# A change to a kernel

A Trainium2 kernel in Tile. Each change is traced through the code before it is run; then its result is given, and at the end why.

## The inputs

From the reference program:

~~~python
D_MODEL = 1024
BATCH = 1
SEQ = 256
DEPTH = 2
GRID_W = 64
CTX_LEN = 256
A_WIDTH = 512
A_GROUPS = 4
CHUNK = 128
MLA_HEADS = 8
QK_NOPE = 64
QK_ROPE = 32
V_DIM = 64
Q_RANK = 256
KV_RANK = 128
ROPE_BASE = 10000.0
Q_BLOCK = 128
C_WIDTH = 512
C_BLOCKS = 8
C_BLOCK_W = C_WIDTH // C_BLOCKS
CONV_W = 4
CONV_LEFT = 2
LRU_C = 8.0
N_BRANCH = 3
BRANCH_W = 512
OFF_AU = 0
OFF_AV = OFF_AU + A_WIDTH
OFF_CQ = OFF_AV + A_WIDTH
OFF_CKV = OFF_CQ + Q_RANK
OFF_KR = OFF_CKV + KV_RANK
OFF_CX = OFF_KR + QK_ROPE
OFF_CG = OFF_CX + C_WIDTH
OFF_GATE = OFF_CG + C_WIDTH
N_IN = OFF_GATE + N_BRANCH * D_MODEL
N_EXPERTS = 16
N_GROUPS = 4
EXPERTS_PER_GROUP = N_EXPERTS // N_GROUPS
TOP_K = 2
D_EXPERT = 512
ROUTED_SCALE = 2.5
EPS = 1e-6
kernel_name = 'hybrid_gated_mixer_moe_trunk'
~~~

The reference program's inputs, by name, type and shape:

~~~text
x: float32 [1, 256, 1024]
c: float32 [1, 1024]
ctx: float32 [1, 256, 1024]
c_ctx: float32 [1024]
w_ada: float32 [2, 1024, 6144]
b_ada: float32 [2, 6144]
w_in: float32 [2, 1024, 5536]
a_ln_g: float32 [2, 512]
a_ln_b: float32 [2, 512]
w_s: float32 [2, 4, 128, 128]
b_s: float32 [2, 4, 128]
q_norm_g: float32 [2, 256]
w_uq: float32 [2, 256, 768]
kv_norm_g: float32 [2, 128]
w_ukv: float32 [2, 128, 1024]
conv_w: float32 [2, 4, 512]
conv_b: float32 [2, 512]
w_r: float32 [2, 2, 8, 64, 64]
b_r: float32 [2, 2, 512]
w_i: float32 [2, 2, 8, 64, 64]
b_i: float32 [2, 2, 512]
lru_lambda: float32 [2, 2, 512]
w_br: float32 [2, 3, 512, 1024]
w_o: float32 [2, 1024, 1024]
ln1_g: float32 [2, 1024]
ln1_b: float32 [2, 1024]
w_router: float32 [1024, 16]
router_bias: float32 [16]
w_gate: float32 [2, 16, 1024, 512]
w_up: float32 [2, 16, 1024, 512]
w_down: float32 [2, 16, 512, 1024]
ln2_g: float32 [2, 1024]
ln2_b: float32 [2, 1024]
~~~

## The kernel

This version passes the check below. Parts that the changes do not touch are left out, as marked.

~~~python
import math
from contextlib import ExitStack
import numpy as np
import concourse.bass as bass
import concourse.tile as tile
from concourse import mybir
from concourse.bass import ds
import concourse._compat as _compat
def _quiet(msg, *args, **kwargs):
    pass
_compat.warn_once_per_call_stack = _quiet
_compat.log.warn_once_per_call_stack = _quiet
# ... lines 13 to 16 left out
F = mybir.dt.float32
FR = mybir.dt.float32r
# ... lines 19 to 24 left out
ET = mybir.EngineType
# ... lines 26 to 28 left out
NL = 2
EPS = 1e-6
ALPHA = (2.0 * NL) ** 0.25
# ... lines 32 to 53 left out
def build(tc, I, out, dbg=None):
    nc = tc.nc
    with ExitStack() as ctx:
        _body(ctx, tc, nc, I, out, dbg or {})
def _body(ctx, tc, nc, I, out, dbg):
    P = ctx.enter_context(tc.tile_pool(name="P", bufs=1))
    PG = ctx.enter_context(tc.tile_pool(name="PG", bufs=NPG))
    XP = ctx.enter_context(tc.tile_pool(name="XP", bufs=8))
    PS = ctx.enter_context(tc.tile_pool(name="PS", bufs=4, space=PSUM))
    DR = ctx.enter_context(tc.tile_pool(name="DR", bufs=1, space=DRAM))
    ctx.enter_context(tc.manual_schedule())
    pe, act, dve, pool, sp = nc.tensor, nc.scalar, nc.vector, nc.gpsimd, nc.sync
    def dump(name, src):
        if name in dbg:
            pool.dma_start(dbg[name], src)
    def acc():
        return PS.tile([128, 512], F, tag="acc", name="acc", bufs=4)
    def sd():
        return PS.tile([128, 512], F, tag="sd", name="sd", bufs=4)
    def page(dt=F):
        return PG.tile([128, 2048], dt, tag="pg", name="pg")
    def xtile():
        return XP.tile([128, 512], F, tag="x", name="x")
# ... lines 77 to 84 stand in the diff
    dve.memset(ones, 1.0)
    mhalf = P.tile([128, 8], F, name="mhalf")
    dve.memset(mhalf, -0.5)
    cond = P.tile([128, 8, 32], F, name="cond")
    dve.memset(cond, 0.0)
    craw = P.tile([128, 8, 2], F, name="craw")
    act.dma_start(craw, I["cond"])
    act.activation(cond[:, :, 0:2], craw, AF.Silu)
    wrt = P.tile([128, 8, 16], F, name="wrt")
    rbias = P.tile([128, 16], F, name="rbias")
    rope = P.tile([128, 256], F, name="rope")
    ramp = P.tile([128, 2, 16], F, name="ramp")
    pool.iota(ramp[:, 0], pattern=[[-1, 16]], base=16, channel_multiplier=0,
              allow_small_or_imprecise_dtypes=True)
    pool.iota(ramp[:, 1], pattern=[[32, 16]], base=0, channel_multiplier=0,
              allow_small_or_imprecise_dtypes=True)
    low = P.tile([128, 4, 4], F, name="low")
    pool.memset(low, 0.0)
# ... lines 103 to 148 stand in the diff
        for a, s in enumerate(srcs):
            dve.bn_stats(st[:, a, :], s)
        mv = P.tile([128, 4], F, tag="mv", name="mv", bufs=4)
        dve.bn_aggr(mv[:, 0:2], st)
        pool.tensor_scalar(mv[:, 2:3], mv[:, 1:2], EPS, None, op0=ALU.add)
        pool.tensor_tensor(mv[:, 2:3], mv[:, 2:3], mhalf[:, 0:1], op=ALU.pow)
# ... lines 155 to 172 stand in the diff
        return raw[:, 2 * (p % 2):2 * (p % 2) + 2, :]
    def load_page(key, src):
        streams[key] = []
        for a in range(src.shape[-1] // 2048):
            t = page()
            sp.dma_start(t, src[:, 2048 * a:2048 * a + 2048])
            streams[key].append(t)
    orders, lates, loaded = [], [], [0] * NL
    for l in range(NL):
        ada = [("ada", l, i, h) for i in range(2, 5) for h in range(2)]
        late = [("ada", l, 5, h) for h in range(2)]
        if l + 1 < NL:
            ada += late
            ada += [("ada", l + 1, 1, h) for h in range(2)]
            late = [("ada", l + 1, 0, h) for h in range(2)]
        else:
            ada, late = ada + late, []
        o = []
        for ch, n in zip(HEADS[l], ADAS[l]):
            o += [("in", ch)] + [ada.pop(0) for _ in range(n)]
        for kb in range(3):
            o += [("in", CH_G + 2 * kb)]
            if ada:
                o += [ada.pop(0)]
            o += [("br", kb, 0)]
            if ada:
                o += [ada.pop(0)]
            o += [("in", CH_G + 2 * kb + 1), ("br", kb, 1)]
            if kb < 2 and ada:
                o += [ada.pop(0)]
        assert not ada
        o += [("wo", 0), ("wo", 1)]
        orders.append(o)
        lates.append(late)
    def load_next(l):
# ... lines 208 to 211 left out
        if o[0] == "ada":
            load_page(o, I["wada"][o[1], 2 * o[2] + o[3]])
        else:
            src = I[{"in": "win", "br": "wbr", "wo": "wo"}[o[0]]][l, o[1]]
            load_page((l,) + o, src if o[0] != "br" else src[:, 2048 * o[2]:2048 * o[2] + 2048])
        return True
    def load_cols(l):
        cols = P.tile([128, NCOL], F, tag="cols", name="cols")
        pool.dma_start(cols, I["cols"][l])
        lc = P.tile([128, 6, 8], F, tag="lc", name="lc")
# ... lines 222 to 243 left out
    def h_pages():
        for n in ("hi", "lo"):
            H[n] = [page(FR).rearrange("p (k t) -> p k t", k=4) for _ in range(2)]
    for l in range(NL):
        first = l == 0
        tiles = (0, 1, 2, 3) if first else (2, 3)
        T = len(tiles)
        CAP = 512 if first else 256
# ... lines 252 to 258 stand in the diff
        if first:
            h_pages()
        hhi, hlo = H["hi"], H["lo"]
        aux = {}
        def fetch(nm):
            for n in (range(6) if nm == "b" else (6,)):
                aux[n] = k2("aux")
                pool.dma_start(aux[n], I["aux"][l, :, n * 512:(n + 1) * 512])
        def k2(name="k2", dt=F):
            return K2.tile([128, 512], dt, tag="k2", name=name)
        def w_uq(k, h):
            return aux[2 * k + h // 4][:, (h % 4) * 128:(h % 4) * 128 + 128]
        def split(raw, tiles=None):
            hi, lo = tiles or [WP.tile([128, 2, 512], FR, tag="w" + nm, name="w" + nm) for nm in ("hi", "lo")]
            act.activation(hi, raw, AF.Copy)
            dve.tensor_tensor(lo, raw, hi.bitcast(F), op=ALU.subtract)
# ... lines 275 to 283 left out
        def h_tok(k, i, s=None):
            s = s or slice(128 * i, 128 * i + 128)
            return hhi[k // 4][:, k % 4, s], hlo[k // 4][:, k % 4, s]
        def in_units(ch, idx, evac, channel_major=False, width=lambda i: slice(0, 512)):
            us = []
            state = {}
            for p in range(4):
                def prep(p=p):
                    state[p] = presplit.pop((l, ch, p), None) or split(in_raw(l, ch, p))
                def mm(p=p):
                    hi, lo = state.pop(p)
                    if p == 0:
                        state["ps"] = [acc() for _ in idx]
                    for n, i in enumerate(idx):
                        ps = state["ps"][n]
                        for kk in range(2):
                            k = 2 * p + kk
                            if channel_major:
                                s = slice(128 * i, 128 * i + 128)
# ... lines 303 to 308 left out
                us.append(Unit(prep, mm))
            return us
        ysplit = {}
        def br_units(kb, n, evac):
            us = []
            state = {}
            for p in range(2):
                def prep(p=p):
                    raw = streams[l, "br", kb, n][0].rearrange("p (k c) -> p k c", k=4)
                    state[p] = split(raw[:, 2 * p:2 * p + 2, :])
                def mm(p=p):
                    need(ORDERS[l][kb])
                    hi, lo = state.pop(p)
                    if p == 0:
                        state["ps"] = [acc() for _ in tiles]
                    for a, i in enumerate(tiles):
                        ps = state["ps"][a]
                        s = slice(128 * a, 128 * a + 128)
                        for kk in range(2):
                            k = 2 * p + kk
                            yh, yl = ysplit[ORDERS[l][kb]][k]
                            mm3(ps, (yh[:, s], yl[:, s]), (hi[:, kk, :], lo[:, kk, :]), k == 0, k == 3)
                        if p == 1:
                            evac(a, i, ps)
# ... lines 333 to 345 stand in the diff
        credit = {}
        def step(g):
            try:
                next(g[1])
# ... lines 350 to 365 left out
        qs = slice(0, 512) if first else slice(256, 512)
        cx, cg = {}, {}
        def ev_cx(n, i, ps):
            cx[i] = k2("cx")
            act.activation(cx[i], ps, AF.Copy)
# ... lines 371 to 373 left out
        def gen_c():
            xc = {}
            for c in range(4):
# ... lines 377 to 381 left out
                for k, o, i in ((0, slice(2, 256), slice(0, 254)), (1, slice(1, 256), slice(0, 255)),
                                (3, slice(0, 255), slice(1, 256))):
# ... lines 384 to 387 left out
            for d in range(2):
                for cc in ((0, 1, 2, 3),):
                    A, G, S = {}, {}, {}
                    for c in cc:
                        q = 4 * d + c
                        pr, pi = sd(), sd()
                        pe.matmul(pr, wbd[2 * d][:, 128 * c:128 * c + 128], xc[c], start=True, stop=True)
                        pe.matmul(pi, wbd[2 * d + 1][:, 128 * c:128 * c + 128], xc[c], start=True, stop=True)
                        S[c], G[c], A[c] = k2("S"), k2("G"), k2("A")
                        act.activation(S[c], pr, AF.Tanh, scale=0.5, bias=lc[:, 4, q:q + 1])
                        act.activation(G[c], pi, AF.Tanh, scale=0.5, bias=lc[:, 5, q:q + 1])
                        act.activation(A[c], S[c], AF.Exp, scale=lc[:, 3, q:q + 1], bias=lc[:, 3, q:q + 1])
# ... lines 400 to 402 left out
                        dve.tensor_tensor(a2, A[c], A[c], op=ALU.mult)
# ... lines 404 to 407 left out
                    for c in cc:
                        dve.tensor_tensor(G[c], G[c], S[c], op=ALU.mult)
                        if d == 0:
                            dve.tensor_tensor_scan(S[c], A[c], G[c], 0.0, op0=ALU.mult, op1=ALU.add)
                            rec[c] = S[c]
                        else:
                            dve.tensor_tensor_scan(S[c][:, 255::-1], A[c][:, 255::-1], G[c][:, 255::-1], 0.0,
# ... lines 415 to 437 left out
        def gen_a():
            gb, bb = k2("lnb"), k2("lnb")
# ... lines 440 to 457 left out
            for g in range(4):
                pt = sd()
# ... lines 460 to 471 left out
        ms = P.tile([128, 4, 2], F, tag="ms", name="ms")
# ... lines 473 to 477 left out
        def gen_b():
# ... lines 479 to 503 left out
            for b in range(2):
                pt = sd()
# ... lines 506 to 510 left out
            pt = sd()
# ... lines 512 to 516 left out
            pt = sd()
# ... lines 518 to 550 left out
            def scores(h):
                sm = P.tile([128, 2, 4], F, tag="sm", name="sm", bufs=2)
                bank = {}
# ... lines 554 to 562 left out
                mt = slice(0, 4) if first else slice(2, 4)
# ... lines 564 to 578 left out
            def ptrans(h):
                for n, g in enumerate(groups):
                    pt = sd()
                    for b in range(4):
                        s = slice(128 * b, 128 * b + 128)
                        pe.transpose(pt[:, s], Pr[h, g][:, s], ident)
                    PT[h, g] = k2("PT")
                    if n == 2:
                        act.activation(PT[h, g], pt, AF.Copy)
                    else:
                        dve.tensor_copy(PT[h, g], pt)
            ysplit[YB] = []
            def pv(hp):
                po = sd()
                for g in groups:
                    for a, i in enumerate(g):
                        nk = 4 if i >= 2 else 2
                        oc = 128 * (i if first else i - 2)
                        for b in range(nk):
                            for hh in range(2):
                                h = 2 * hp + hh
                                pb = 2 * a + b
                                pe.matmul(po[64 * hh:64 * hh + 64, oc:oc + 128], V[b][:, 64 * h:64 * h + 64],
                                          PT[h, g][:, 128 * pb:128 * pb + 128], start=b == 0, stop=b == nk - 1,
                                          skip_group_check=True)
                hi, lo = k2("yhi", FR), k2("ylo", FR)
                act.activation(hi[:, :NT], po[:, :NT], AF.Copy)
                dve.tensor_tensor(lo[:, :NT], po[:, :NT], hi[:, :NT].bitcast(F), op=ALU.subtract)
                ysplit[YB].append((hi, lo))
# ... lines 608 to 641 left out
        def gen_wo():
            for n in range(2):
                for k in range(8):
                    raw = streams[l, "wo", n][k // 4].rearrange("p (k c) -> p k c", k=4)[:, k % 4]
                    hi, lo = k2("wohi", FR), k2("wolo", FR)
                    act.activation(hi, raw, AF.Copy)
                    dve.tensor_tensor(lo, raw, hi.bitcast(F), op=ALU.subtract)
                    wosp[n, k] = (hi, lo)
# ... lines 650 to 660 stand in the diff
               CH_C0: (ev_c0, False, range(4), c0w),
               CH_AU: (ev_au, False, tiles), CH_AV: (ev_av, False, tiles)}
        units = []
        starts, fetches, ends = {}, {}, {}
        for o in orders[l]:
# ... lines 666 to 669 left out
            elif o[0] == "in":
                kb, n = divmod(o[1] - CH_G, 2)
                units += in_units(o[1], list(tiles), ev_gate)
                if (kb, n) == (2, 1):
                    starts[len(units)] = [("wo", gen_wo(), (("wo", 0), ("wo", 1)), 4)]
            elif o[0] == "br":
                units += br_units(o[1], o[2], ev_br(o[1], o[2]))
            elif o[0] == "ada":
                units.append(ada_unit(o[1:]))
        for n, (nm, g, y, chs) in enumerate((("c", gen_c, YC, (CH_CX, CH_CG)), ("b", gen_b, YB, (CH_C0,)),
                                             ("a", gen_a, YA, (CH_AU, CH_AV)))):
            at = max(ends[ch] for ch in chs) + STARTS[l][n]
            starts.setdefault(at, []).append((nm, g(), (y,), RATE[l][n]))
            if n:
                fetches.setdefault(max(at - FETCH[l][n - 1], 1 if not first else 3), []).append(nm)
        n0, ahead = 0, 0
        if first:
            stctx = ExitStack()
# ... lines 688 to 698 stand in the diff
                cxp.append(page())
                sp.dma_start(cxp[h], I["win"][0, CH_CX, :, 2048 * h:2048 * h + 2048])
# ... lines 701 to 708 stand in the diff
                    k = 4 * h + kk
                    hf[kk] = ST.tile([128, 512], F, tag="hf", name="hf", bufs=4)
                    dve.tensor_scalar(hf[kk][:, 0:256], xT[h][:, kk, 0:256], modc[:, 1, 1, k:k + 1],
                                      modc[:, 0, 1, k:k + 1], op0=ALU.mult, op1=ALU.add)
                    act.activation(hf[kk][:, 256:512], xT[h][:, kk, 256:512], AF.Identity,
                                   scale=modc[:, 1, 0, k:k + 1], bias=modc[:, 0, 0, k:k + 1])
                for kk in q:
                    act.activation(hhi[h][:, kk, :], hf[kk], AF.Copy)
                    dve.tensor_tensor(hlo[h][:, kk, :], hf[kk], hhi[h][:, kk, :].bitcast(F), op=ALU.subtract)
# ... lines 718 to 730 left out
            pool.dma_start(rope, I["rope"])
            pool.dma_start(wrt, I["wrt"])
            pool.dma_start(rbias, row_bc(I["rbias"], 0, 16))
# ... lines 734 to 736 left out
        K2 = mixctx.enter_context(tc.tile_pool(name=f"K2_{l}", bufs=K2N[l], reuse_waits="tile"))
        wbd = []
        for n in range(4):
            t = k2("wbd")
            pool.dma_start(t, I["wbd"][l, :, n * 512:(n + 1) * 512])
            wbd.append(t)
# ... lines 743 to 747 left out
        for n, un in enumerate(units):
            if n < n0:
                continue
            for nm in fetches.get(n, ()):
                fetch(nm)
            gens.extend(starts.get(n, ()))
            while ahead < min(n + 3, len(units)) and (ahead <= n + 1 or units[n + 1].free):
# ... lines 755 to 761 stand in the diff
        flo = [page(FR).rearrange("p (i c) -> p i c", i=2) for _ in range(T // 2)]
        lg = PS.tile([128, 512], F, tag="sd", name="lg", bufs=4)
        mT = {}
        def m_trans(i):
            mT[i] = []
            for h in range(2):
                pt = sd()
                for c in range(4):
                    pe.transpose(pt[:, 128 * c:128 * c + 128], M[i, h][:, 128 * c:128 * c + 128], ident)
                hi, lo = k2("mhi", FR), k2("mlo", FR)
                act.activation(hi, pt, AF.Copy, scale=0.5)
                dve.scalar_tensor_tensor(lo, pt, 0.5, hi.bitcast(F), op0=ALU.mult, op1=ALU.subtract)
                mT[i].append((hi, lo))
            if first:
# ... lines 776 to 782 stand in the diff
        ytile = {}
        def o_mm(i):
            ytile[i] = []
            for n in range(2):
                need(("wo", n))
                ps = acc()
                for k in range(8):
                    s = slice(128 * (k % 4), 128 * (k % 4) + 128)
                    hi, lo = mT[i][k // 4]
                    mm3(ps, (hi[:, s], lo[:, s]), wosp[n, k], k == 0, k == 7)
                ytile[i].append(ps)
        def ln1(a, i):
            m = 1 if i < 2 else 0
            for n in range(2):
                t = k2("t")
                dve.tensor_tensor(t, ytile[i][n], bc[m, "g1", n], op=ALU.mult)
                dve.scalar_tensor_tensor(X[i][n], X[i][n], ALPHA, t, op0=ALU.mult, op1=ALU.add)
            mv = norm_stats(X[i], None, K2)
            neg_mu_rstd(mv)
            for n in range(2):
                act.activation(X[i][n], X[i][n], AF.Identity, scale=mv[:, 2:3], bias=mv[:, 3:4])
# ... lines 804 to 810 stand in the diff
                dve.tensor_tensor(fr[:, n], fr[:, n], bc[m, "B", n], op=ALU.add)
                act.activation(fhi[a // 2][:, a % 2, 512 * n:512 * n + 512], fr[:, n], AF.Copy)
        def fsplit(a, i):
            for n in range(2):
                s = slice(512 * n, 512 * n + 512)
                dve.tensor_tensor(flo[a // 2][:, a % 2, s], fraw[i][:, n], fhi[a // 2][:, a % 2, s].bitcast(F),
                                  op=ALU.subtract)
        late = []
        def route(a, i):
            m = 1 if i < 2 else 0
            fT = []
            for n in range(2):
                pt = sd()
                for c in range(4):
                    pe.transpose(pt[:, 128 * c:128 * c + 128], X[i][n][:, 128 * c:128 * c + 128], ident)
                t = k2("fT")
                for c in range(4):
                    k, cs = 4 * n + c, slice(128 * c, 128 * c + 128)
                    if n == 0 or a < T - 1:
                        act.activation(t[:, cs], pt[:, cs], AF.Identity, scale=modc[:, 1, m, k:k + 1],
                                       bias=modc[:, 0, m, k:k + 1])
                    else:
                        dve.tensor_scalar(t[:, cs], pt[:, cs], modc[:, 1, m, k:k + 1], modc[:, 0, m, k:k + 1],
                                          op0=ALU.mult, op1=ALU.add)
                fT.append(t)
            for k in range(8):
                pe.matmul(lg[:, 16 * a:16 * a + 16], fT[k // 4][:, 128 * (k % 4):128 * (k % 4) + 128], wrt[:, k, :],
                          start=k == 0, stop=k == 7, skip_group_check=True)
        m_trans(tiles[0])
        for a, i in enumerate(tiles):
# ... lines 841 to 851 left out
            if a == T - 2:
                for o in lates[l]:
                    load_page(o, I["wada"][o[1], 2 * o[2] + o[3]])
                    late.append(ada_unit(o[1:]))
# ... lines 856 to 865 left out
        def R(n):
            return rt[:, n, :W16].rearrange("p (t e) -> p t e", e=16)
        def Rg(n, w=4):
            return rt[:, n, :W16].rearrange("p (t g e) -> p t g e", t=T, g=4)
        s_, sel, m1, m2, t0, t1 = R(0), R(1), R(2), R(3), R(4), R(5)
        rx = k2("rx")
        rs = P.tile([128, 4, 4, 4], F, tag="rs", name="rs")
        act.activation(s_, lg[:, :W16].rearrange("p (t e) -> p t e", e=16), AF.Tanh, scale=0.5)
        dve.scalar_tensor_tensor(sel, s_, 0.5, rbias[:, None, :].to_broadcast([128, T, 16]), op0=ALU.mult, op1=ALU.add)
        def pairs(dst, src, op):
            dve.tensor_tensor(dst[:, :, 0:3], src[:, :, 0:1].to_broadcast([128, 4 * T, 3]), src[:, :, 1:4], op=op)
            dve.tensor_tensor(dst[:, :, 3:5], src[:, :, 1:2].to_broadcast([128, 4 * T, 2]), src[:, :, 3:1:-1], op=op)
            dve.tensor_tensor(dst[:, :, 5], src[:, :, 2], src[:, :, 3], op=op)
        sg4 = rt[:, 1, :W16].rearrange("p (q e) -> p q e", e=4)
        sums = rt[:, 4:6, :].rearrange("p a b -> p (a b)")[:, 0:24 * T].rearrange("p (q k) -> p q k", k=6)
# ... lines 881 to 894 left out
        dve.tensor_tensor(ahead_[1], ahead_[1], low[:, None, :, :].to_broadcast(wide), op=ALU.mult)
        dve.tensor_tensor(ahead_[0], ahead_[0], ahead_[1], op=ALU.add)
        rk = rt[:, 6, :W16].rearrange("p (q e) -> p q e", e=4)
        dve.tensor_reduce(rk, ahead_[0], axis=AX.X, op=ALU.add)
        mb = P.tile([128, 4, 16], BF, tag="mb", name="mb")
        mb4 = mb[:, :T].rearrange("p t (g e) -> p (t g) e", e=4)
        dve.scalar_tensor_tensor(mb4, rk, 1.5, gm.rearrange("p t g -> p (t g)")[:, :, None].to_broadcast([128, 4 * T, 4]),
                                 op0=ALU.is_lt, op1=ALU.mult)
        NC = 24
        cls = P.tile([128, 4, NC], BF, tag="cls", name="cls")
# ... lines 905 to 909 left out
        pc = sd()
        for a in range(T):
            pe.matmul(pc[:, 128:128 + NC], ones, cls[:, a, :], start=a == 0, stop=a == T - 1, skip_group_check=True)
        for a in range(T):
            for b in range(a + 1):
                pe.matmul(pc[:, NC * a:NC * a + NC], tri if b == a else ones, cls[:, b, :], start=b == 0, stop=b == a,
                          skip_group_check=True)
        n6 = P.tile([128, NC], F, tag="n6", name="n6")
        p6 = P.tile([128, NC], F, tag="p6", name="p6")
        one = P.tile([128, NC], F, tag="one", name="one")
        dve.memset(one, 1.0)
        dve.tensor_copy(n6, pc[:, 128:128 + NC])
        dve.tensor_tensor_scan(p6, one, n6, 0.0, op0=ALU.mult, op1=ALU.add)
        dve.tensor_tensor(p6, p6, n6, op=ALU.subtract)
        place = rt[:, 4:6, :].rearrange("p a b -> p (a b)")[:, 0:T * NC].rearrange("p (t c) -> p t c", c=NC)
        dve.tensor_tensor(place, pc[:, :T * NC].rearrange("p (t c) -> p t c", c=NC),
                          p6[:, None, :].to_broadcast([128, T, NC]), op=ALU.add)
        dve.tensor_tensor(place, place, cls[:, :T], op=ALU.mult)
        pos = P.tile([128, 4], F, tag="pos", name="pos")
# ... lines 929 to 932 left out
        PB = moe.enter_context(tc.tile_pool(name=f"PB_{l}", bufs=NPB, reuse_waits="tile"))
        xg_ctx = ExitStack()
        W2 = xg_ctx.enter_context(tc.tile_pool(name=f"W2_{l}", bufs=2, reuse_waits="tile"))
        XG = xg_ctx.enter_context(tc.tile_pool(name=f"XG_{l}", bufs=1, reuse_waits="tile"))
# ... lines 937 to 939 left out
        ring = [(e, nm, h) for e in ORDER for nm, h in (("wg", 0), ("wu", 0), ("wg", 1), ("wu", 1), ("wd", 0), ("wd", 1))]
# ... lines 941 to 945 left out
        def feed(upto):
            while fed[0] < min(upto, len(ring)):
                n = fed[0]
                e, nm, h = ring[n]
                t = pbpage() if kinds[n % NPAGE] == "pb" else page()
                sp.dma_start(t, I[nm][l, e, :, 2048 * h:2048 * h + 2048])
                streams[l, nm, e, h] = t
                fed[0] += 1
        oh = pbpage(FR)[:, :T * CAP].rearrange("p (a c) -> p a c", c=CAP)
        feed(len(early))
        xs_ = [W2.tile([128, 8, 128], F, tag="xs", name="xs") for _ in range(2)]
        xo = W2.tile([128, 8, 128], F, tag="xo", name="xo", bufs=1)
# ... lines 958 to 960 left out
        pool.memset(XgT[:, :, CAP:], 0.0)
        for a in range(T):
            dve.tensor_scalar(oh[:, a, :], io, pos[:, a:a + 1], None, op0=ALU.is_equal)
        gb = []
# ... lines 965 to 971 stand in the diff
        RR = (CAP - M0) // 64
        n4, p4 = n6.rearrange("p (g k) -> p g k", k=6), p6.rearrange("p (g k) -> p g k", k=6)
        cnt = W2.tile([128, 8, 16], F, name="cnt", bufs=1)
        tot, nA, a0, b0_ = (cnt[:, n].rearrange("p (g e) -> p g e", e=4) for n in range(4))
# ... lines 976 to 979 left out
        dve.tensor_tensor(nA[:, :, 0], p4[:, :, 3], p4[:, :, 0], op=ALU.subtract)
# ... lines 981 to 986 left out
        ci = W2.tile([1, 2 + 3 * 10, 16], I32, name="ci", bufs=1)
        cf = xs_[0].rearrange("p a b -> p (a b)")[0:1, 0:640].rearrange("p (n b e) -> p n b e", n=4, b=10)
        for b, (r0, Mb) in enumerate(blocks):
# ... lines 990 to 992 left out
        dve.tensor_tensor(cf[:, 2, :NB], cnt[0:1, 2, None, :].to_broadcast(wide), cf[:, 0, :NB], op=ALU.add)
        dve.tensor_scalar(ci[:, 22:22 + NB], cf[:, 2, :NB], float(CAP), None, op0=ALU.min)
        dve.tensor_tensor(cf[:, 0, :NB], cnt[0:1, 1, None, :].to_broadcast(wide), cf[:, 0, :NB], op=ALU.subtract)
        dve.scalar_tensor_tensor(ci[:, 2:2 + NB], cf[:, 0, :NB], 0.0, cf[:, 1, :NB], op0=ALU.max, op1=ALU.min)
        dve.tensor_scalar(cf[:, 3, :NB], cf[:, 0, :NB], 0.0, None, op0=ALU.min)
        dve.tensor_tensor(cf[:, 3, :NB], cnt[0:1, 3, None, :].to_broadcast(wide), cf[:, 3, :NB], op=ALU.subtract)
        dve.tensor_scalar(ci[:, 12:12 + NB], cf[:, 3, :NB], float(CAP), None, op0=ALU.min)
        dve.tensor_copy(ci[:, 0], cnt[0:1, 0])
        for k in range(8):
            ps = acc()
            s = slice(128 * k, 128 * k + 128)
# ... lines 1004 to 1006 left out
            act.activation(XgT[:, k, 0:CAP], ps[:, :CAP], AF.Copy)
        wt = P.tile([128, 2, 4], F, tag="wt", name="wt")
        yif = P.tile([128, 2, 4], F, tag="yif", name="yif")
        yii = P.tile([128, 2, 4], U32, tag="yii", name="yii")
        cmp = W2.tile([128, 16, 8], F, name="cmp", bufs=1)
        def rows():
            dve.tensor_scalar(s_, s_, 0.5, 0.5, op0=ALU.mult, op1=ALU.add)
            rk = rt[:, 6, :W16].rearrange("p (t e) -> p t e", e=16)
            for c, m in ((0, m1), (1, m2)):
                dve.scalar_tensor_tensor(m, rk, float(c), mb[:, :T], op0=ALU.is_equal, op1=ALU.mult)
# ... lines 1017 to 1024 left out
            dve.tensor_tensor(cmp[:, :, :RR], cnt[:, 4, :, None].to_broadcast([128, 16, RR]),
                              ramp[:, 1, None, :RR].to_broadcast([128, 16, RR]), op=ALU.is_gt)
            dve.tensor_reduce(cnt[:, 4], cmp[:, :, :RR], axis=AX.X, op=ALU.add)
            dve.tensor_tensor_scan(cnt[:, 5], one[:, 0:16], cnt[:, 4], 0.0, op0=ALU.mult, op1=ALU.add)
            dve.tensor_tensor(cnt[:, 5], cnt[:, 5], cnt[:, 4], op=ALU.subtract)
# ... lines 1030 to 1032 left out
            dve.scalar_tensor_tensor(cnt[:, 7], cnt[:, 5], float(M0), cnt[:, 6], op0=ALU.subtract, op1=ALU.subtract)
            dve.tensor_tensor(cnt[:, 4], cnt[:, 1], cnt[:, 2], op=ALU.add)
            dve.tensor_tensor(cnt[:, 4], cnt[:, 4], cnt[:, 3], op=ALU.subtract)
# ... lines 1036 to 1039 left out
            dve.tensor_tensor(sel, sel, cnt[:, 4, None, :].to_broadcast([128, T, 16]), op=ALU.mult)
# ... lines 1041 to 1082 left out
        def up(e, b, ks):
# ... lines 1084 to 1087 left out
            N = 1024 // ng
            for k in ks:
                for j in range(ng):
                    w = wg if j < ng // 2 else wu
                    c = (j % (ng // 2)) * N
                    pe.matmul(gu[Mb * j:Mb * j + Mb, :N], xv[:, k, 0:Mb], w[k // 4][:, k % 4, c:c + N],
                              start=k == 0, stop=k == 7, skip_group_check=True)
        def gate(e, b):
            gu, hh = bufs_of(e, b)[0:2]
            N = 8 * blocks[b][1]
            act.activation(hh[:, :N], gu[0:64, :N], AF.Silu)
            dve.tensor_tensor(hh[:, :N], hh[:, :N], gu[64:128, :N], op=ALU.mult)
        def turn(e, b):
            _, hh, pt, _, hT, _ = bufs_of(e, b)
            w = 4 * blocks[b][1]
            o = 64 if b else 0
            for c in range(w // 64):
                pe.transpose(pt[:, 64 * c:64 * c + 64], hh[:, 128 * c:128 * c + 128], ident[o:o + 64, o:o + 64])
            act.activation(hT[:, :w], pt[:, :w], AF.Copy)
        def down(e, b):
            r0, Mb = blocks[b]
            ng = 128 // Mb
            N = 1024 // ng
            _, _, _, yp, hT, y = bufs_of(e, b)
            wd = [streams[l, "wd", e, h].rearrange("p (k c) -> p k c", k=2) for h in range(2)]
            hT3 = hT.rearrange("p (a b) -> p a b", b=64)
            for f in range(4):
# ... lines 1115 to 1119 left out
                for j in range(ng):
                    pe.matmul(yp[Mb * j:Mb * j + Mb, :N], lt, wd[f // 2][:, f % 2, N * j:N * j + N],
                              start=f == 0, stop=f == 3, skip_group_check=True)
            for j in range(ng):
                src, dst = yp[Mb * j:Mb * j + Mb, :N], y[:, N * j:N * j + N]
                if j % 2:
                    dve.tensor_copy(dst, src)
                else:
                    act.activation(dst, src, AF.Copy)
            if b == 0:
                rows = slice(e * M0, e * M0 + Mb)
            else:
                rows = ds(nc.values_load(ci[0:1, 1, e:e + 1], engines=[ET.Pool], min_val=1024,
                                         max_val=2048 - (r0 - M0) - Mb) + (r0 - M0), Mb)
            st = pool.dma_start(ys[rows, :], y)
            for o in stores:
                tc.declare_no_dep(st.ins, o.ins, reason="other rows")
            stores.append(st)
# ... lines 1138 to 1156 left out
                before()
        bp, bt, B2 = [], [], {}
        def b2(key, rows, m):
            if not bt:
                bp.append(pbpage().rearrange("p (a c) -> p a c", c=512))
# ... lines 1162 to 1168 stand in the diff
                dve.tensor_copy(B2[key], ps)
# ... lines 1170 to 1181 stand in the diff
        for q in range(RES[l], 2 * T):
            residual(q)
        rows()
        gate(ORDER[0], 0)
        for q, e in enumerate(ORDER):
# ... lines 1187 to 1201 left out
            over(e, 1, v)
            feed(NPAGE + 6 * (q + 1))
            if q < PIPE[l]:
                up(ORDER[q + 1], 0, range(8))
                gate(ORDER[q + 1], 0)
# ... lines 1207 to 1213 stand in the diff
        dgp, hq = pbpage(), pbpage().rearrange("p (a c) -> p a c", c=512)
        dg = {}
        for a in range(T):
            for c in range(2):
                o = 128 * (2 * a + c)
                dg[a, c] = dgp[:, o:o + 128]
                dve.tensor_scalar(dg[a, c], ident, wt[:, c, a:a + 1], None, op0=ALU.mult)
        if first:
            ch = HEADS[1][0]
            for p in range(PRE):
                w = pbpage(FR).rearrange("p (n k c) -> p n k c", n=2, k=2)
                presplit[1, ch, p] = split(in_raw(1, ch, p), (w[:, 0], w[:, 1]))
        yg = {}
        for i in ((2, 3, 0, 1) if first else tiles):
            a = tiles.index(i)
            for c in range(2):
                t = CB.tile([128, D], F, tag="yg", name="yg", bufs=2 * T)
# ... lines 1231 to 1236 left out
        def comb(a, i):
            m = 1 if i < 2 else 0
            for n in range(2):
                ps = sd()
# ... lines 1241 to 1243 left out
                dve.tensor_tensor(t, ps, B2["g2", m, n], op=ALU.mult)
# ... lines 1245 to 1248 left out
        def norm(a, i):
            m = 1 if i < 2 else 0
            for n in range(2):
                x = X[i][n]
                act.activation(x, x, AF.Identity, scale=mv[i][:, 2:3], bias=mv[i][:, 3:4])
                if not first:
                    dve.tensor_tensor(x, x, B2["ln2_g", n], op=ALU.mult)
                    pool.tensor_tensor(x, x, B2["ln2_b", n], op=ALU.add)
                    sp.dma_start(out[128 * a:128 * a + 128, 512 * n:512 * n + 512], x)
        def turned(a, i):
            m = 1 if i < 2 else 0
            for n in range(2):
                pt, h = sd(), hq[:, 2 * (a % 2) + n, :]
                for c in range(4):
                    pe.transpose(pt[:, 128 * c:128 * c + 128], X[i][n][:, 128 * c:128 * c + 128], ident)
                for c in range(4):
                    k, cs = 4 * n + c, slice(128 * c, 128 * c + 128)
                    if c < TA:
                        act.activation(h[:, cs], pt[:, cs], AF.Identity, scale=modc[:, 1, m, k:k + 1],
                                       bias=modc[:, 0, m, k:k + 1])
                    else:
                        dve.tensor_scalar(h[:, cs], pt[:, cs], modc[:, 1, m, k:k + 1], modc[:, 0, m, k:k + 1],
# ... lines 1271 to 1274 left out
                act.activation(hi, h3, AF.Copy)
                dve.tensor_tensor(lo, h3, hi.bitcast(F), op=ALU.subtract)
# ... lines 1277 to 1283 left out
        if first:
            for i in (2, 3):
                for n in range(2):
                    pool.tensor_tensor(X[i][n], X[i][n], B2["ln2_g", n], op=ALU.mult)
                    pool.tensor_tensor(X[i][n], X[i][n], B2["ln2_b", n], op=ALU.add)
# ... lines 1289 to 1297 stand in the diff
def _ktile(w):
    *b, k, n = w.shape
    return np.moveaxis(w.reshape(*b, k // 128, 128, n), -3, -2)
def layout(x, c, ctx, c_ctx, w_ada, b_ada, w_in, a_ln_g, a_ln_b, w_s, b_s, q_norm_g, w_uq, kv_norm_g, w_ukv,
           conv_w, conv_b, w_r, b_r, w_i, b_i, lru_lambda, w_br, w_o, ln1_g, ln1_b, w_router, router_bias,
           w_gate, w_up, w_down, ln2_g, ln2_b):
    z = lambda *s: np.zeros(s, np.float32)
    A = {}
    X = np.concatenate([ctx[0], x[0]], axis=0)
# ... lines 1307 to 1316 stand in the diff
    ch = [w_in[:, :, 1440:1952], w_in[:, :, 1952:2464], c0, w_in[:, :, 0:512], w_in[:, :, 512:1024]]
    for kb in range(3):
        for n in range(2):
            o = [2464 + ORDERS[l][kb] * 1024 + n * 512 for l in range(NL)]
            ch.append(np.stack([w_in[l, :, o[l]:o[l] + 512] for l in range(NL)]))
    A["win"] = np.stack([_ktile(t).reshape(NL, 128, 4096) for t in ch], axis=1)
    wb = np.stack([w_br[l, list(ORDERS[l])] for l in range(NL)]).reshape(NL, 3, 4, 128, 2, 512)
    A["wbr"] = wb.transpose(0, 1, 3, 4, 2, 5).reshape(NL, 3, 128, 4096)
    A["wo"] = w_o.reshape(NL, 8, 128, 2, 512).transpose(0, 3, 2, 1, 4).reshape(NL, 2, 128, 4096)
    uq = w_uq.reshape(NL, 256, 8, 96)
    rp = uq[..., 64:].reshape(NL, 256, 8, 2, 2, 8)[..., ::-1, :].reshape(NL, 256, 8, 32)
    uq = np.concatenate([uq, rp], axis=-1).reshape(NL, 2, 128, 1024).transpose(0, 2, 1, 3).reshape(NL, 128, 2048)
    ukv = w_ukv.reshape(NL, 128, 8, 128)
    ws = w_s.transpose(0, 3, 1, 2).reshape(NL, 128, 512)
    A["aux"] = np.concatenate([uq, ukv[..., :64].reshape(NL, 128, 512), ukv[..., 64:].reshape(NL, 128, 512), ws],
                              axis=-1)
    bd = z(NL, 128, 2, 2, 4, 128)
    for n, w in enumerate((w_r, w_i)):
        for b in range(8):
            o = 64 * (b % 2)
            bd[:, o:o + 64, :, n, b // 2, o:o + 64] = w[:, :, b].transpose(0, 2, 1, 3)
    A["wbd"] = bd.reshape(NL, 128, 2048)
    col = lambda a: a.reshape(NL, -1, 128).transpose(0, 2, 1)
    A["cols"] = np.concatenate([
# ... lines 1341 to 1350 stand in the diff
    A["wrt"] = _ktile(w_router)
    inv = np.float32(10000.0) ** (-np.arange(8, dtype=np.float32) / np.float32(8))
    t = np.arange(256)
    tab = z(128, 256)
# ... lines 1355 to 1360 left out
    A["rope"] = tab
    return {k: np.ascontiguousarray(A[k], dtype=np.float32) for k in SHAPES}
def program(dbg=()):
    import concourse.bacc as bacc
    nc = bacc.Bacc("TRN2", target_bir_lowering=False, num_devices=1)
    I = {k: nc.dram_tensor("in_" + k, s, F, kind="ExternalInput").ap() for k, s in SHAPES.items()}
    out = nc.dram_tensor("out", (256, D), F, kind="ExternalOutput").ap()
    dd = {k: nc.dram_tensor(k, s, F, kind="ExternalOutput").ap() for k, s in dbg}
    with tile.TileContext(nc) as tc:
        build(tc, I, out, dd)
    return nc
def kernel(**inputs):
# ... lines 1373 to 1376 left out
    return r.results[0]["out"].reshape(1, 256, D)
~~~

## The check

Each version is built for the chip and then run in the instruction-level simulator with its race detector on. The run must end, and the outputs must be finite and agree with the reference within bounds. A version can fail by a data race, a semaphore race, a deadlock, NaN or inf, wrong values, a read of memory that it has not written, or a refusal by the build. The simulator fills memory that was never written with NaN and refuses most reads of bytes that still belong to an earlier tile. Tile gives a tile its slot at its first write; tiles of one tag take their slots in the order in which the code first writes them, while other ready work may be reordered; a deadlock over slots is found when the kernel is built.

## Change 1, to the kernel above

~~~diff
--- before.py
+++ after.py
@@ -77,8 +77,9 @@
     rt = P.tile([128, 10, 64], F, name="rt")
     jp = rt[:, 0:2, :].rearrange("p a b -> p (a b)").bitcast(I32)
     pool.iota(jp, pattern=[[1, 128]], base=0, channel_multiplier=-1)
-    ident = P.tile([128, 128], F, name="ident")
-    dve.tensor_scalar(ident, jp, 0.0, None, op0=ALU.is_equal)
+    identr = P.tile([128, 128], FR, name="identr")
+    ident = identr.bitcast(F)
+    dve.tensor_scalar(identr, jp, 0.0, None, op0=ALU.is_equal)
     tri = P.tile([128, 128], BF, name="tri")
     dve.tensor_scalar(tri, jp, 0.0, None, op0=ALU.is_gt)
     ones = P.tile([128, 128], BF, name="ones")
@@ -103,46 +104,36 @@
     for j in range(1, 4):
         pool.memset(low[:, j, 0:j], 1.0)
     modc = P.tile([128, 2, 2, 8], F, name="modc")
-    modb = P.tile([128, 4, 2, 128], F, name="modb")
-    moda = P.tile([128, 2, 2, 128], F, name="moda")
-    pick = P.tile([128, 2, 4, 128], F, name="pick")
-    pool.memset(pick, 0.0)
-    for j in range(4):
-        pool.memset(pick[32 * j:32 * j + 1, 0, j, :], 1.0)
-        pool.memset(pick[32 * j:32 * j + 2, 1, j, :], 1.0)
-    pool.tensor_tensor(pick[:, 1], pick[:, 1], pick[:, 0], op=ALU.subtract)
+    MA, MB, MC = (P.tile([128, 512], F, name="m" + n) for n in "abc")
+    ROWS = {2: (MA, 0), 5: (MA, 1), 3: (MB, 0), 0: (MB, 1), 4: (MC, 0), 1: (MC, 1)}
     ys = DR.tile([2048, D], F, name="ys")
     def bcast(dst, src_ap):
         pool.dma_start(dst, src_ap)
     def row_bc(t, off, n):
         return bass.AP(tensor=t.tensor, offset=t.offset + off, ap=[[0, 128], [1, n]])
-    def spread(ps, rows, m):
-        for j in range(4):
-            pe.matmul(ps[:, 128 * j:128 * j + 128], pick[:, m, j, :], rows,
-                      start=True, stop=True)
-    def ada_mm(l, i, h, src):
+    def part(s):
+        return slice(64 * s, 64 * s + 64)
+    def spread(ps, rows, s, j, m=0):
+        r = 64 * s + 32 * j + m
+        if isinstance(rows, tuple):
+            one = identr[part(s), r:r + 1].to_broadcast([64, 128])
+            pe.matmul(ps, one, rows[0][part(s)], start=True, stop=False)
+            pe.matmul(ps, one, rows[1][part(s)], start=False, stop=True)
+        else:
+            pe.matmul(ps, ident[part(s), r:r + 1].to_broadcast([64, 128]), rows[part(s)], start=True, stop=True)
+    def load_bias(l, i):
+        t, s = ROWS[i]
+        pool.dma_start(t[part(s)], I["bada"][l, i])
+    def ada_half(i, h, srcs):
+        t, s = ROWS[i]
         ps = sd()
-        for k in range(8):
+        for q in range(2):
             for j in range(4):
-                pe.matmul(ps[32 * j:32 * j + 32, :128], cond[:, k, :], src(j, k),
-                          start=k == 0, stop=k == 7, skip_group_check=True)
-        return ps
-    def load_bias(l, i, h):
-        bt = P.tile([128, 128], F, tag="bada", name="bada", bufs=2)
-        pool.dma_start(bt, I["bada"][l, i, h])
-        return bt
-    def ada_fin(l, i, h, ps, bt, K2=None, tag="st"):
-        if i >= 2 or l > 0:
-            mt = modb[:, i - 2, h, :] if i >= 2 else moda[:, i, h, :]
-            dve.tensor_tensor(mt, ps[:, :128], bt, op=ALU.add)
-            return
-        mt = K2.tile([128, 128], F, tag=tag, name="mt")
-        dve.tensor_tensor(mt, ps[:, :128], bt, op=ALU.add)
-        pt = sd()
-        pe.transpose(pt[:, :128], mt, ident)
-        dve.tensor_scalar(modc[:, i, :, 4 * h:4 * h + 4],
-                          pt[:, :128].rearrange("p (j r) -> p r j", r=32)[:, 0:2, :],
-                          1.0 if i == 1 else 0.0, None, op0=ALU.add)
+                pe.matmul(ps[32 * j:32 * j + 32, :], cond[:, 4 * h + 2 * q + j // 2, :],
+                          srcs[q][:, j // 2, 512 * (j % 2):512 * (j % 2) + 512],
+                          start=q == 0, stop=q == 1, skip_group_check=True)
+        for k in range(2):
+            dve.tensor_tensor(t[part(s)], t[part(s)], ps[64 * k:64 * k + 64, :], op=ALU.add)
     def norm_stats(srcs, key, K2):
         n = len(srcs)
         st = P.tile([128, n, 6], F, tag="bst", name="bst", bufs=2)
@@ -155,18 +146,20 @@
         return mv
     def neg_mu_rstd(mv):
         dve.scalar_tensor_tensor(mv[:, 3:4], mv[:, 0:1], -1.0, mv[:, 2:3], op0=ALU.mult, op1=ALU.mult)
-    def fold(a, b, g, o):
-        t = rt[:, 0:4, :].rearrange("p (h a) b -> p h (a b)", h=2)
-        dve.scalar_tensor_tensor(t, a, 1.0, o, op0=ALU.add, op1=ALU.mult)
-        dve.tensor_tensor(b, b, t, op=ALU.add)
-        dve.scalar_tensor_tensor(a, a, 1.0, g, op0=ALU.add, op1=ALU.mult)
-    def columns(rows, bank):
-        for i in range(2):
+    def fold(s, ln):
+        p = part(s)
+        t = rt[p, 0:8, :].rearrange("p a b -> p (a b)")
+        dve.scalar_tensor_tensor(t, MC[p], 1.0, ln[p, 1], op0=ALU.add, op1=ALU.mult)
+        dve.tensor_tensor(MB[p], MB[p], t, op=ALU.add)
+        dve.scalar_tensor_tensor(MC[p], MC[p], 1.0, ln[p, 0], op0=ALU.add, op1=ALU.mult)
+    def columns(s, bank):
+        p = part(s)
+        for i, t in enumerate((MB, MC)):
             pt = bank()
-            for n in range(2):
-                pe.transpose(pt[:, 128 * n:128 * n + 128], rows[:, i, n, :], ident)
-            dve.tensor_copy(modc[:, i].rearrange("p r (h j) -> p r h j", h=2),
-                            pt[:, 0:256].rearrange("p (h j r) -> p r h j", h=2, r=32)[:, 0:2])
+            for c in range(4):
+                pe.transpose(pt[:, 64 * c:64 * c + 64], t[p, 128 * c:128 * c + 128], ident[p, p])
+            dve.tensor_copy(modc[:, i].rearrange("p m (j c) -> p m j c", j=2),
+                            pt[:, 0:256].rearrange("p (c j r) -> p r j c", c=4, j=2)[:, 0:2])
     streams, presplit = {}, {}
     def in_raw(l, ch, p):
         raw = streams[l, "in", ch][p // 2].rearrange("p (k n) -> p k n", k=4)
@@ -252,7 +245,7 @@
         M0 = 64
         if not first:
             cols, lc = nextcols
-        lnv = P.tile([128, 4, 2, 128], F, tag="lnv", name="lnv")
+        lnv = P.tile([128, 2, 512], F, tag="lnv", name="lnv")
         pool.dma_start(lnv, I["lnv"][l])
         mixctx = ExitStack()
         WP = mixctx.enter_context(tc.tile_pool(name=f"W_{l}", bufs=2, reuse_waits="tile"))
@@ -333,13 +326,11 @@
                 us.append(Unit(prep, mm))
             return us
         def ada_unit(a):
-            bt = []
             def prep():
-                bt.append(load_bias(*a))
+                if a[2] == 0:
+                    load_bias(*a[:2])
             def mm():
-                t = [h.rearrange("p (j k c) -> p j k c", j=2, k=8) for h in streams[("ada",) + a]]
-                ps = ada_mm(*a, lambda j, k: t[j // 2][:, j % 2, k, :])
-                ada_fin(*a, ps, bt[0])
+                ada_half(*a[1:], [t.rearrange("p (k c) -> p k c", k=2) for t in streams[("ada",) + a]])
             return Unit(prep, mm, True)
         done = set()
         gens = []
@@ -650,11 +641,18 @@
                     yield
                 done.add(("wo", n))
         bc = {}
+        msplit = {}
         def load_bc(m):
+            if not msplit:
+                for nm, t, tag in (("A", MC, "whi"), ("B", MB, "whi"), ("g1", MA, "wlo")):
+                    w = WP.tile([128, 2, 512], FR, tag=tag, name="ms")
+                    msplit[nm] = (w[:, 0], w[:, 1])
+                    act.activation(w[0:64, 0], t[0:64], AF.Copy)
+                    dve.tensor_tensor(w[0:64, 1], t[0:64], w[0:64, 0].bitcast(F), op=ALU.subtract)
             for n in range(2):
-                for nm, i in (("A", 2), ("B", 1), ("g1", 0)):
+                for nm in ("g1", "A", "B"):
                     ps = sd()
-                    spread(ps, modb[:, i, n, :], m)
+                    spread(ps, msplit[nm], 0, n, m)
                     bc[m, nm, n] = k2("bc")
                     act.activation(bc[m, nm, n], ps, AF.Copy)
         evs = {CH_CX: (ev_cx, True, range(4)), CH_CG: (ev_cg, True, range(4), lambda i: qs),
@@ -688,11 +686,11 @@
             ST = stctx.enter_context(tc.tile_pool(name="ST", bufs=4))
             t_ada, xT, cxp = {}, [], []
             b0 = ST.tile([128, 2, 2, 128], F, name="b0", bufs=1)
-            sp.dma_start(b0, I["bada"][0, 0:2].rearrange("i h p c -> p i h c"))
+            sp.dma_start(b0, I["bada0"].rearrange("i h p c -> p i h c"))
             for h in range(2):
                 for i in (1, 0):
                     t = ST.tile([128, 4096], F, tag="adaw", name="adaw", bufs=3)
-                    sp.dma_start(t, I["wada"][0, 2 * i + h])
+                    sp.dma_start(t, I["wada0"][2 * i + h])
                     t_ada[i, h] = t.rearrange("p (j k c) -> p j k c", j=4, k=8)
                 xT.append(ST.tile([128, 4, 512], F, tag="xT", name="xT", bufs=2))
                 sp.dma_start(xT[h], I["xT"][:, 4 * h:4 * h + 4])
@@ -701,8 +699,17 @@
             streams[0, "in", CH_CX] = cxp
             loaded[0] = 1
             def ada0(i, h):
-                ps = ada_mm(0, i, h, lambda j, k: t_ada[i, h][:, j, k, :])
-                ada_fin(0, i, h, ps, b0[:, i, h, :], ST)
+                ps, pt = sd(), sd()
+                for k in range(8):
+                    for j in range(4):
+                        pe.matmul(ps[32 * j:32 * j + 32, :128], cond[:, k, :], t_ada[i, h][:, j, k, :],
+                                  start=k == 0, stop=k == 7, skip_group_check=True)
+                mt = ST.tile([128, 128], F, tag="st", name="mt")
+                dve.tensor_tensor(mt, ps[:, :128], b0[:, i, h, :], op=ALU.add)
+                pe.transpose(pt[:, :128], mt, ident)
+                dve.tensor_scalar(modc[:, i, :, 4 * h:4 * h + 4],
+                                  pt[:, :128].rearrange("p (j r) -> p r j", r=32)[:, 0:2, :],
+                                  1.0 if i == 1 else 0.0, None, op0=ALU.add)
             def modulate(h, q):
                 hf = {}
                 for kk in q:
@@ -755,7 +762,7 @@
                 units[ahead].prep()
                 ahead += 1
             if n == len(units) - 3:
-                fold(modb[:, 2], modb[:, 1], lnv[:, 0], lnv[:, 1])
+                fold(0, lnv)
             un.mm()
             advance()
         fhi = [page(FR).rearrange("p (i c) -> p i c", i=2) for _ in range(T // 2)]
@@ -776,7 +783,7 @@
                 X[i] = [xtile(), xtile()]
                 for n in range(2):
                     pool.dma_start(X[i][n], I["xtk"][:, i, 512 * n:512 * n + 512])
-        columns(modb[:, 1:3], sd)
+        columns(0, sd)
         load_bc(1 if first else 0)
         if first:
             dve.tensor_scalar(rbias, rbias, 0.5, None, op0=ALU.add)
@@ -804,7 +811,7 @@
         fraw = {}
         def fmod(a, i):
             m = 1 if i < 2 else 0
-            fr = WP.tile([128, 2, 512], F, tag="whi", name="fraw")
+            fr = WP.tile([128, 2, 512], F, tag="wlo", name="fraw")
             fraw[i] = fr
             for n in range(2):
                 dve.tensor_tensor(fr[:, n], X[i][n], bc[m, "A", n], op=ALU.mult)
@@ -965,7 +972,7 @@
         for n in range(2):
             for v in range(2):
                 gb.append(sd())
-                spread(gb[-1], lnv[:, v, n, :], 0)
+                spread(gb[-1], lnv[:, v], 0, n)
         blocks = [(0, 64), (64, 32), (96, 32)]
         blocks += [(128, 32), (160, 32)] + [(r, 64) for r in range(192, CAP, 64)] if first else [(128, 64), (192, 64)]
         NB = len(blocks)
@@ -1162,7 +1169,7 @@
                 bt.extend(bp[-1][:, a, :] for a in range(4))
             B2[key] = bt.pop(0)
             ps = sd() if len(B2) % 2 else acc()
-            spread(ps, rows, m)
+            spread(ps, rows, 1, key[-1], m)
             if len(B2) % 2:
                 act.activation(B2[key], ps, AF.Copy)
             else:
@@ -1170,12 +1177,12 @@
         def load_b2():
             for m in ((1, 0) if first else (0,)):
                 for n in range(2):
-                    b2(("g2", m, n), modb[:, 3, n, :], m)
+                    b2(("g2", m, n), MA, m)
             if first:
-                columns(moda, acc)
+                columns(1, acc)
             for n in range(2):
-                b2(("ln2_g", n), lnv[:, 2, n, :], 0)
-                b2(("ln2_b", n), lnv[:, 3, n, :], 0)
+                b2(("ln2_g", n), lnv[:, 0], 0)
+                b2(("ln2_b", n), lnv[:, 1], 0)
         for e in ORDER[:2]:
             take(e, 0)
         up(ORDER[0], 0, range(8))
@@ -1207,7 +1214,7 @@
         if first:
             load_next(l + 1)
             load_next(l + 1)
-            fold(moda[:, 1], moda[:, 0], lnv[:, 2], lnv[:, 3])
+            fold(1, lnv)
         load_b2()
         xg_ctx.close()
         CB = moe.enter_context(tc.tile_pool(name=f"CB_{l}", bufs=1, reuse_waits="tile"))
@@ -1289,9 +1296,9 @@
         moe.close()
 SHAPES = {
     "xT": (128, 8, 512), "xtk": (128, 4, 1024), "cond": (128, 8, 2), "wada": (NL, 12, 128, 4096),
-    "bada": (NL, 6, 2, 128, 128), "win": (NL, 11, 128, 4096), "wbr": (NL, 3, 128, 4096), "wo": (NL, 2, 128, 4096),
+    "bada0": (2, 2, 128, 128), "wada0": (4, 128, 4096), "bada": (NL, 6, 64, 512), "win": (NL, 11, 128, 4096), "wbr": (NL, 3, 128, 4096), "wo": (NL, 2, 128, 4096),
     "aux": (NL, 128, 3584), "wbd": (NL, 128, 2048), "cols": (NL, 128, NCOL), "a_ln_g": (NL, 512),
-    "a_ln_b": (NL, 512), "lnv": (NL, 128, 4, 2, 128),
+    "a_ln_b": (NL, 512), "lnv": (NL, 128, 2, 512),
     "wg": (NL, NE, 128, 4096), "wu": (NL, NE, 128, 4096), "wd": (NL, NE, 128, 4096), "wrt": (128, 8, 16),
     "rbias": (16,), "rope": (128, 256),
 }
@@ -1307,10 +1314,14 @@
     A["xT"] = X.T.reshape(8, 128, 512).transpose(1, 0, 2)
     A["xtk"] = X.reshape(4, 128, 1024).transpose(1, 0, 2)
     A["cond"] = np.stack([c[0].reshape(8, 128).T, c_ctx.reshape(8, 128).T], axis=-1)
-    A["wada"] = w_ada.reshape(NL, 8, 128, 12, 4, 128).transpose(0, 3, 2, 4, 1, 5).reshape(NL, 12, 128, 4096)
-    ba = z(NL, 6, 2, 4, 32, 128)
-    ba[:, :, :, :, 0:2, :] = b_ada.reshape(NL, 6, 2, 4, 1, 128)
-    A["bada"] = ba.reshape(NL, 6, 2, 128, 128)
+    A["wada0"] = w_ada[0, :, 0:2048].reshape(8, 128, 4, 4, 128).transpose(2, 1, 3, 0, 4).reshape(4, 128, 4096)
+    A["wada"] = w_ada.reshape(NL, 2, 4, 128, 6, 1024).transpose(0, 4, 1, 3, 2, 5).reshape(NL, 12, 128, 4096)
+    ba = z(2, 2, 4, 32, 128)
+    ba[:, :, :, 0:2, :] = b_ada[0, 0:2048].reshape(2, 2, 4, 1, 128)
+    A["bada0"] = ba.reshape(2, 2, 128, 128)
+    ba = z(NL, 6, 2, 32, 512)
+    ba[:, :, :, 0:2, :] = b_ada.reshape(NL, 6, 2, 1, 512)
+    A["bada"] = ba.reshape(NL, 6, 64, 512)
     kr = w_in[:, :, 1408:1440]
     krs = kr.reshape(NL, 1024, 2, 2, 8)[:, :, :, ::-1].reshape(NL, 1024, 32)
     c0 = np.concatenate([w_in[:, :, 1024:1408], kr, krs, z(NL, 1024, 64)], axis=-1)
@@ -1341,10 +1352,10 @@
         conv_w.reshape(NL, 4, 4, 128).transpose(0, 3, 2, 1).reshape(NL, 128, 16), col(conv_b), col(b_r), col(b_i),
         col(lru_lambda), col(q_norm_g), col(kv_norm_g), col(b_s)], axis=-1)
     A.update(a_ln_g=a_ln_g, a_ln_b=a_ln_b, rbias=router_bias)
-    ln = z(NL, 4, 32, 4, 2, 128)
+    ln = z(NL, 2, 2, 32, 2, 512)
     for n, v in enumerate((ln1_g, ln1_b, ln2_g, ln2_b)):
-        ln[:, :, 0:2, n] = v.reshape(NL, 2, 4, 1, 128).transpose(0, 2, 3, 1, 4)
-    A["lnv"] = ln.reshape(NL, 128, 4, 2, 128)
+        ln[:, n // 2, :, 0:2, n % 2] = v.reshape(NL, 2, 1, 512)
+    A["lnv"] = ln.reshape(NL, 128, 2, 512)
     A["wg"] = _ktile(w_gate).reshape(NL, NE, 128, 4096)
     A["wu"] = _ktile(w_up).reshape(NL, NE, 128, 4096)
     A["wd"] = _ktile(w_down).reshape(NL, NE, 128, 4096)
~~~

### Trace

1. Hunks in diff order.
 - `identr` (FR) replaces `ident`, which becomes a bitcast view.
 - `modb`, `moda`, `pick` and the `bada` tiles go; `MA, MB, MC` [128,512] and `ROWS` come; `spread`, `load_bias` and `ada_half` are rewritten (tag "sd" banks).
 - `fold` and `columns` work on 64-partition halves; the `rt` scratch is now rows 0:8.
 - `lnv` becomes [128,2,512].
 - `ada_unit` loads the bias only at h == 0.
 - `load_bc` makes `msplit` from WP tags "whi" and "wlo" and emits g1, A, B.
 - The prologue reads `bada0` and `wada0`; `ada0` is inlined.
 - Calls to `fold`, `columns`, `spread` and `b2` change; `fraw` moves from "whi" to "wlo".
 - `SHAPES` and `layout` change for `wada0`, `wada`, `bada0`, `bada`, `lnv`.

2. Identity. `dve.tensor_scalar(identr, jp, 0.0, None, op0=ALU.is_equal)` writes 1.0 and 0.0, exact in FR. Is an FR output from this instruction new? `oh` comes from `pbpage(FR)` and is written by the same form. `.bitcast(F)` on a tile occurs in `split`. Transposes get F data and F identity.

3. `ada_half`, weights. The array is reshaped to (l, kh, kk, p, i, c) and transposed to (l, i, kh, p, kk, c), so index 2i+h holds K blocks 4h..4h+3. `load_page` cuts 4096 into two pages; page q holds kk = 2q and 2q+1, 1024 columns each.
 - First: h=0, q=0, j=0: `cond[:, 0]` with page 0, kk 0, columns 0:512.
 - Middle: h=0, q=1, j=2: `cond[:, 3]` with page 1, second block, which is K block 3, columns 0:512.
 - Last: h=1, q=1, j=3: `cond[:, 7]` with K block 7, columns 512:1024.
 Every block and column half is met once. `start=q == 0` for four j outputs in one bank: would one clear another's bits? The outputs are 32 partitions at 0, 32, 64 and 96. The Trainium skill's PSUM page gives the zero region as bank times written quadrants, so each group owns its quadrant. Output is 512 fp32, one full bank. K is 128 throughout, so there are no differing row tiles.

4. The adds. For k = 0 and 1, `ps[64*k:64*k+64]` holds K parity k, with column half 0 at rows 0:32 and half 1 at rows 32:64; adding both to `t[part(s)]` gives row 64s+32j+m = columns 512j... Operands: one SBUF, one PSUM, SBUF input and output on the same start. The PSUM start may be 64 against SBUF 0; `gate` already has that form with `gu[64:128]`, and the hang rule in the Vector page concerns two SBUF inputs. PSUM supplies only one tensor input, which that memory's page allows.

5. Bias before the adds. `if a[2] == 0: load_bias(*a[:2])` writes all 64 rows. The lists always place h=0 before h=1, and a unit's `prep` precedes its `mm`; the late pair is appended in the same order, though its prep and mm calls are left out. The host array places `b_ada` at rows 32j and 32j+1 and zeros elsewhere; `cond` columns 2:32 are zeroed. No row is unwritten. `ada_half(*a[1:], ...)` gives (i, h, srcs), as the signature asks.

6. Row collisions. Slot 0 holds i = 2, 3, 4; slot 1 holds 5, 0, 1. In layer 0, units fill slot 1 with (0,5), (1,1) and late (1,0), each on a different tile. Layer 1 refills slot 0 and (1,5) after layer 0's `columns`, `load_bc`, `b2` and fold reads in program order, and Tile orders a DMA write behind those readers. No two live vectors share bytes.

7. `fold(0, lnv)` at `len(units) - 3`. The orders end with an "in" (4 units) and a "br" (2 units), so the last ada unit is at index len-7 or earlier: both halves have been added. `ln[p, 1]` is the shift and `ln[p, 0]` the gain, by `n % 2`; partition half `n // 2` is ln1 or ln2. The arithmetic matches the removed `fold`. Scratch is 8*64 = 512 elements. Does rows 4:8 destroy something live? At fold(0), `jp` has been consumed by `tri`, and routing comes later. At fold(1), `place`, `rk`, `sel` and `s_` have been used by `rows()` and lines above; no printed line afterwards reads `rt` in that layer. All SBUF inputs start in one quadrant.

8. `columns`. c=0: `t[p, 0:128]` with `ident[p, p]` gives pt[:, 32j+r] = column 512j+part. c=3 goes to 192:256. The read view (c j r) to r j c, r 0:2, has shape [128,2,2,4], equal to `modc[:, i]` as (m, j, c); index 4j+c is K block 4j+c. MB feeds shift and MC scale, the old order. For s=1 data and identity both start at 64.

9. `spread`. r = 64s+32j+m lies in `part(s)`, so the sum over 64 partitions of `identr[k, r]` times row k picks row r. Ends: s=0,j=0,m=0 gives 0; s=1,j=1,m=0 gives 96; s=0,j=1,m=1 gives 33. Stationary and moving share their start and dtype in both branches. Is a step-0 stationary operand legal? Dim 0 steps whole rows and the step-0 dim is a later element step, which the SBUF page's encoding admits; the Trainium skill does not say anything against it for fp32 or FR. The FR pair accumulates hi then lo with start only on the first. Values agree to far below any likely bound.

10. Callers. `b2` passes s=1 and `key[-1]` = n: MA slot 1 is i=5 (g2), `lnv[:, 0]` at 64+32n is ln2 gain, `lnv[:, 1]` shift. `gb` uses s=0, ln1 gain and shift. `msplit` takes A from MC, B from MB after the fold, g1 from MA; only partitions 0:64 are written and only `part(0)` is read.

11. Slots of WP, bufs=2. A and B hold both "whi" slots; g1 holds one "wlo". All are kept until the last `load_bc`. Could `fraw` block on a slot whose last reader comes later? Layer 1 calls `load_bc(0)` once, before the tiles. In layer 0, m=1 serves tiles 0 and 1 and `load_bc(0)` must come later, in lines left out. The first `fraw` takes the free "wlo" slot; the second needs g1 or the first `fraw` released, so `load_bc(0)` or the first's `fsplit` must precede `fmod` of the second tile. Those lines are not shown, so this stays a risk, not a finding. With g1 still held, the third `fraw` needs the second's `fsplit`.

12. Prologue. `wada0` reshape and transpose equals the old layout for the first 2048 columns; `bada0` likewise, and `b0` keeps its shape. `ps, pt = sd(), sd()` are first written in the same order as before. Bytes per partition in P: removed 4096+2048+4096+1024, added 6144: it shrinks. `lnv` keeps 4096.

13. Bank use: `columns` and `spread` at row tile 64 write freshly obtained banks, each evacuated before reuse; no bank takes two row tiles together.

14. Weighing. No printed line yields a race, unwritten read or wrong index. The riskiest new access is `msplit` held in WP slots across the layer-0 tile loop; moving `fraw` to "wlo" leaves it one slot, and the remainder depends on unseen placement. Next is the step-0 FR stationary operand. The forecast is that the version passes, with a slot deadlock as the leading alternative.

Verdict before the run: it passes the check (chance of passing: 77 in 100).

### Result

The version deadlocked.

~~~text
DeadlockException: Deadlock detected!
Tile mb_4024 (needed by I-4025, InstTensorScalarPtr from kernel.py::908) is waiting for a slot of tag 'mb' (without tag= or offset=, a tile's tag is its name) of pool 'P' (bufs=1); all of that tag's slots are held by mb_99.
If the tiles on a line above must be live at the same time, raise bufs= for their tag or give some of them another tag.
  line 1386, in kernel: nc = program()
  line 1380, in program: with tile.TileContext(nc) as tc:
~~~

## Trying a fix

The message says that `mb_4024` waits for a slot of tag `mb` in pool `P`, whose one slot is held by `mb_99`. The added line `MA, MB, MC = (P.tile([128, 512], F, name="m" + n) for n in "abc")` gives no tag, so the names "ma", "mb" and "mc" become tags, and `mb_99` is `MB`. The mask `mb = P.tile([128, 4, 16], BF, tag="mb", name="mb")` asks for the same slot in routing. In layer 0 `MB` is still needed afterwards: `fold(1, lnv)` and `columns(1, acc)` use its slot 1. Both tiles must live at once, in separate slots. Renaming the three new tiles at their one creation line mends this. The prefix "mod" would collide with `modc`, so "row" serves.

~~~diff
--- before.py
+++ after.py
@@ -105,5 +105,5 @@
         pool.memset(low[:, j, 0:j], 1.0)
     modc = P.tile([128, 2, 2, 8], F, name="modc")
-    MA, MB, MC = (P.tile([128, 512], F, name="m" + n) for n in "abc")
+    MA, MB, MC = (P.tile([128, 512], F, name="row" + n) for n in "abc")
     ROWS = {2: (MA, 0), 5: (MA, 1), 3: (MB, 0), 0: (MB, 1), 4: (MC, 0), 1: (MC, 1)}
     ys = DR.tile([2048, D], F, name="ys")
~~~

The tags become "rowa", "rowb" and "rowc", which no printed tile uses, and the mask gets its own slot of 128 bytes per partition. The change removed 11264 bytes of `P` and added 6144, so space holds. The deadlock may have hidden a later fault: the step-0 stationary operands, the 64-partition reads in `columns`, or slots in layer 1. The `fraw` slots of layer 0 precede the failing line in the code, so they likely hold. Chance of passing: 85 in 100.

The patched version passed the check.

The run confirms that the tag was the fault: with `"row" + n` the build finds no deadlock and the check passes, though the patched version was not run on a chip. The patch cures the fault for the check, adds no order and gives up no part of the change. The forecast's word on the `fraw` slots of layer 0 partly rested on left-out lines, and it said "likely". None of the risks that it listed came true.

## Why change 1 failed

The message states the deciding rule: without `tag=` or `offset=`, a tile's tag is its name. In an SBUF pool opened with `bufs=1`, two tiles under one tag with no `bufs=` of their own therefore take turns in one slot, and the later one waits until the earlier one's last use. Here that last use follows the later tile's first write in program order, and `tc.manual_schedule()` keeps `fold(1, lnv)` behind that write on DVE, so the wait can never end. Before the change, `modb` and `moda` had names of their own, and routing's mask was alone under its tag.

On a chip. The build stops while the instructions are being ordered, so no program exists and nothing reaches a chip.

The trace in hindsight. Step 6 asked only about slots within `ROWS` and closed with "No two live vectors share bytes." It assumed that `MA`, `MB` and `MC` had memory of their own, without forming the names that `name="m" + n` produces. Step 12 missed the same point: "removed 4096+2048+4096+1024, added 6144" counts `MB` as a fresh tag, though its conclusion that `P` shrinks still holds.

Evaluating `"m" + n` for "b" and setting the result beside the printed `tag="mb", name="mb"` in `P` shows the clash before any run.

Step 11 looked for a slot deadlock in the wrong pool. Its worry over `fraw` and g1 in "wlo" applies unchanged to the patched version, which builds, so the worry was not a fault. Step 14's forecast of a pass was wrong, and the slot deadlock whose risk it weighed was placed on these WP slots.

Step 7's premise that the orders end with an "in" and a "br" is inexact: the two "wo" entries follow, and whether those add units is not printed. Its conclusion, "the last ada unit is at index len-7 or earlier", holds all the same, because any units they add come after the last ada unit.

To carry over. When a change adds tiles to a pool with `bufs=1`, write out the tag of each, which is its generated name where no `tag=` or `offset=` is given, and compare it with every tag already in that pool. Under `tc.manual_schedule()` without `engines=`, two SBUF tiles under one such tag, with no `bufs=` of their own, deadlock the build if one is first written while the other, written earlier, still has later uses in program order on the engine of that write.
